# A change to a kernel

A Trainium2 kernel in Tile. Each change is traced through the code before it is run; then its result is given, and at the end why.

## The inputs

From the reference program:

~~~python
D_MODEL = 2048
BATCH = 1
SEQ = 512
DEPTH = 2
GRID_W = 64
CTX_LEN = 256
HEAD_DIM = 128
Q_BLOCK = 128
ROPE_BASE = 10000.0
EPS = 1e-6
NEG_INF = -1e30
A_HEADS = 8
A_QK_DIM = 64
A_V_DIM = 128
B_HEADS = 8
B_KV_HEADS = 2
WINDOW = 128
NBAND = (WINDOW + Q_BLOCK - 1) // Q_BLOCK
PAD = NBAND * Q_BLOCK
BAND = (2 * NBAND + 1) * Q_BLOCK
C_HEADS = 8
C_KV_HEADS = 2
D_HEADS = 8
D_Q_RANK = 512
D_KV_RANK = 256
D_NOPE = 128
D_ROPE = 64
D_V = 128
A_Q = A_HEADS * 2 * A_QK_DIM
A_K = A_HEADS * 2 * A_QK_DIM
A_V = A_HEADS * A_V_DIM
A_IN = A_Q + A_K + A_V
B_Q = B_HEADS * HEAD_DIM
B_K = B_KV_HEADS * HEAD_DIM
B_V = B_KV_HEADS * HEAD_DIM
B_IN = B_Q + B_K + B_V
C_Q = C_HEADS * HEAD_DIM
C_K = C_KV_HEADS * HEAD_DIM
C_V = C_KV_HEADS * HEAD_DIM
C_IN = C_Q + C_K + C_V
D_IN = D_Q_RANK + D_KV_RANK + D_ROPE
MIX_WIDTH = A_HEADS * A_V_DIM + B_HEADS * HEAD_DIM
EVEN_IN = A_IN + B_IN + MIX_WIDTH
ODD_IN = C_IN + D_IN + MIX_WIDTH
N_EVEN = (DEPTH + 1) // 2
N_ODD = DEPTH // 2
def setup_inputs(seed: int = 0) -> dict:
    key = jax.random.key(seed)
    ks = jax.random.split(key, 23)
    n = lambda k, shape, s: jax.random.normal(k, shape, jnp.float32) * s
    gain = lambda k, shape: 1.0 + 0.02 * jax.random.normal(k, shape, jnp.float32)
    return {
        "x": n(ks[0], (BATCH, SEQ, D_MODEL), 1.0),
        "c": n(ks[1], (BATCH, D_MODEL), 1.0),
        "ctx": n(ks[2], (BATCH, CTX_LEN, D_MODEL), 1.0),
        "c_ctx": n(ks[3], (D_MODEL,), 1.0),
        "w_mod": n(ks[4], (DEPTH, D_MODEL, 3 * D_MODEL), 0.5 * D_MODEL ** -0.5),
        "b_mod": n(ks[5], (DEPTH, 3 * D_MODEL), 0.01),
        "norm_g": gain(ks[6], (DEPTH, D_MODEL)),
        "w_o": n(ks[7], (DEPTH, MIX_WIDTH, D_MODEL), MIX_WIDTH ** -0.5),
        "final_g": gain(ks[8], (D_MODEL,)),
        "e_w_in": n(ks[9], (N_EVEN, D_MODEL, EVEN_IN), D_MODEL ** -0.5),
        "a_lam_q1": n(ks[10], (N_EVEN, A_QK_DIM), 0.1),
        "a_lam_k1": n(ks[11], (N_EVEN, A_QK_DIM), 0.1),
        "a_lam_q2": n(ks[12], (N_EVEN, A_QK_DIM), 0.1),
        "a_lam_k2": n(ks[13], (N_EVEN, A_QK_DIM), 0.1),
        "a_sub_g": gain(ks[14], (N_EVEN, A_V_DIM)),
        "b_sink": n(ks[15], (N_EVEN, B_HEADS), 1.0),
        "o_w_in": n(ks[16], (N_ODD, D_MODEL, ODD_IN), D_MODEL ** -0.5),
        "c_q_g": gain(ks[17], (N_ODD, HEAD_DIM)),
        "c_k_g": gain(ks[18], (N_ODD, HEAD_DIM)),
        "d_q_a_g": gain(ks[19], (N_ODD, D_Q_RANK)),
        "d_kv_a_g": gain(ks[20], (N_ODD, D_KV_RANK)),
        "d_w_q_b": n(ks[21], (N_ODD, D_Q_RANK, D_HEADS * (D_NOPE + D_ROPE)), D_Q_RANK ** -0.5),
        "d_w_kv_b": n(ks[22], (N_ODD, D_KV_RANK, D_HEADS * (D_NOPE + D_V)), D_KV_RANK ** -0.5),
    }
def setup_inputs(seed=0):
    import zlib
    import numpy as np
    out = dict(_drawn_inputs(seed))
    spreads = {}
    factors = {'b_mod': 8.0,
     'norm_g': 8.0,
     'final_g': 23.87,
     'a_lam_q1': 8.0,
     'a_lam_k1': 3.508,
     'a_lam_q2': 200.0,
     'a_lam_k2': 3.92,
     'a_sub_g': 8.0,
     'b_sink': 8.0,
     'c_q_g': 8.0,
     'c_k_g': 8.0,
     'd_q_a_g': 8.0,
     'd_kv_a_g': 8.0,
     'd_w_q_b': 5.155}
    for name, (base, spread) in spreads.items():
        noise = np.random.default_rng([zlib.crc32(name.encode()), seed]).standard_normal(out[name].shape)
        drawn = base * np.exp(spread * noise) if base else spread * noise
        out[name] = __import__('jax').numpy.asarray(drawn.astype(out[name].dtype))
    for name, factor in factors.items():
        out[name] = (out[name] * factor).astype(out[name].dtype)
    return out
~~~

## The kernel

This version passes the check below. Parts that the changes do not touch are left out, as marked.

~~~python
# ... lines 1 to 3 stand in the diff
import concourse.tile as tile
from concourse import mybir
from concourse._compat import with_exitstack
F32 = mybir.dt.float32
F32R = mybir.dt.float32r
AF = mybir.ActivationFunctionType
ALU = mybir.AluOpType
AX = mybir.AxisListType
PSUM = bass.MemoryType.PSUM
DRAM = bass.MemoryType.DRAM
P = 128
D_MODEL = 2048
NCH = D_MODEL // P
SEQ = 512
CTX = 256
TOK = SEQ + CTX
EPS = 1e-6
NEG = -1e30
GRID_W = 64
A_Q0, A_K0, A_V0 = 0, 1024, 2048
B_Q0, B_K0, B_V0 = 3072, 4096, 4352
E_G0 = 4608
C_Q0, C_K0, C_V0 = 0, 1024, 1280
D_CQ0, D_CKV0, D_KPE0 = 1536, 2048, 2304
O_G0 = 2432
LAM_INIT = 0.2
V_C, V_CC, V_NG, V_SUB, V_CQ, V_CK, V_QA, V_KVA, V_FG = 0, 16, 32, 64, 65, 66, 67, 71, 73
NV1 = 89
@with_exitstack
def trunk_kernel(ctx: ExitStack, tc: tile.TileContext, T):
    nc = tc.nc
    out = T["out"]
    const = ctx.enter_context(tc.tile_pool(name="const", bufs=1))
    hp = ctx.enter_context(tc.tile_pool(name="hp", bufs=32))
    wp = ctx.enter_context(tc.tile_pool(name="wp", bufs=4))
    sm = ctx.enter_context(tc.tile_pool(name="sm", bufs=6))
    dr = ctx.enter_context(tc.tile_pool(name="dr", bufs=1, space=DRAM))
    psj = ctx.enter_context(tc.tile_pool(name="psj", bufs=3, space=PSUM))
    pss = ctx.enter_context(tc.tile_pool(name="pss", bufs=1, space=PSUM))
    pst = ctx.enter_context(tc.tile_pool(name="pst", bufs=2, space=PSUM))
    pso = ctx.enter_context(tc.tile_pool(name="pso", bufs=1, space=PSUM))
    att = ExitStack()
    sp = {}
    for nme, bufs in (("s3", 11), ("tm", 3), ("ep", 3), ("pp", 1)):
        sp[nme] = att.enter_context(tc.tile_pool(name=nme, bufs=bufs))
    def sbanks():
        return pss.tile([P, 1024], F32, tag="S", name="S")
    def slot(name):
        return sp["s3"].tile([P, TOK], F32, tag="s3", name=name)
    def slotr(name):
        return sp["s3"].tile([P, TOK], F32R, tag="s3", name=name)
    def oslot(name):
        return sp["s3"].tile([P, TOK], F32, tag="o", name=name, bufs=2)
    def sgslot(name):
        return sp["s3"].tile([P, TOK], F32, tag="sg", name=name, bufs=2)
    def tmp(name):
        return sp["tm"].tile([P, TOK], F32, tag="tmp", name=name)
    def hslot(name, dt=F32R):
        return hp.tile([P, TOK], dt, tag="hT", name=name)
    x1d = [dr.tile([P, SEQ], F32, name=f"x1d{j}") for j in range(NCH)]
    xad = [dr.tile([P, TOK], F32, name=f"xad{j}") for j in range(NCH)]
    yd = [[dr.tile([P, TOK], F32, name=f"yd{l}_{j}") for j in range(NCH)] for l in range(2)]
    sgd = [dr.tile([P, SEQ], F32, name=f"sgd{j}") for j in range(8)]
    vrow = sp["ep"].tile([P, TOK], F32, name="e")[:, 0:2 * P]
# ... lines 68 to 72 left out
    ident = identr.bitcast(F32)
# ... lines 74 to 77 left out
    tp = pst.tile([P, 512], F32, name="T")
    nc.tensor.transpose(out=tp[:, :NV1], in_=vrow[:NV1, 0:P], identity=ident[:NV1, :NV1])
    nc.vector.tensor_copy(vcol, tp[:, :NV1])
    tp = pst.tile([P, 512], F32, name="T")
# ... lines 82 to 96 left out
    def mod_finish(l, k0, nk, src, nv=2):
# ... lines 98 to 105 left out
    def mod_first(k):
        acc = pst.tile([P, 512], F32, name="T")
        for sec in range(2):
            at = 0
            while at < NCH:
                if sec == 0 and k < 14:
                    n = min(6, NCH - at)
                    raw = hslot("mraw0", F32)
                elif (at > 0) == (sec > 0):
                    n = 8
                    raw = wp.tile([P, 1024], F32, name="mraw", bufs=2)
                else:
                    n = 8
                    raw = sp["pp"].tile([P, 6, 256], F32, tag="ptl" if (k % 2 if k < 14 else sec) else "pth", name="mraw1")
                    raw = raw.rearrange("p a b -> p (a b)")
                rv = raw[:, :n * P].rearrange("p (k c) -> p k c", k=n)
                last_raw[0] = nc.sync.dma_start(raw[:, :n * P], T["wm0"][k, sec][:, at * P:(at + n) * P])
                for i in range(n):
                    j = (at + i) % 4
                    nc.tensor.matmul(acc[32 * j:32 * j + 32, P * sec:P * sec + P], lhsT=sil[:, at + i, :],
                                     rhs=rv[:, i, :], start=(at + i < 4), stop=(at + i >= NCH - 4),
                                     tile_position=(0, 32 * j))
                at += n
                if sec == 0 or at < NCH:
                    yield
        asb = sp["ep"].tile([P, TOK], F32, name="e")[:, 0:256]
        nc.scalar.copy(asb, acc[:, :256])
        mp = acc[:, 256:260].rearrange("p (s v) -> p s v", s=2)
        for sec in range(2):
            nc.tensor.matmul(mp[:, sec, :], lhsT=asb[:, P * sec:P * sec + P], rhs=sel, start=True, stop=True)
        for sec in range(2):
            mod_finish(0, k + NCH * (1 - sec), 1, mp[:, sec:sec + 1, :])
        yield
    def mod_later(l, b, nv, behind=None):
        macc = sm.tile([P, 2, 512], F32, name="macc", bufs=1)
        for r in range(8):
            raw = wp.tile([P, 1024], F32, name="mraw", bufs=2)
            rv = raw.rearrange("p (k c) -> p k c", k=2)
            with tc.issue_after(behind.ins) if behind is not None else nullcontext():
                nc.sync.dma_start(raw, T["wm1"][b + 4 if l else b - 8, r])
            for i in range(2):
                for v in range(nv):
                    sc = silc[:, 16 * v + 2 * r + i:16 * v + 2 * r + i + 1]
                    if r == 0 and i == 0:
                        nc.scalar.mul(macc[:, v, :], rv[:, i, :], sc)
                    elif v == 1:
                        nc.scalar.mul(rv[:, i, :], rv[:, i, :], sc)
                        nc.gpsimd.tensor_tensor(macc[:, v, :], macc[:, v, :], rv[:, i, :], op=ALU.add)
# ... lines 154 to 161 stand in the diff
                at = 4 * i + 2 * v
                nc.tensor.matmul(mp[:, at:at + 2], lhsT=macc[:, v, 128 * i:128 * i + 128],
                                 rhs=ones[:, 0:2], start=True, stop=True)
        mod_finish(l, 4 * b, 4, mp[:, 0:16].rearrange("p (a v o) -> p a v o", v=2, o=2)[:, :, 0:nv, 0], nv)
        yield
    def shift(l, k, v):
        return modc[l][:, k, v:v + 1]
    def ascale(l, k, v):
        return modc[l][:, NCH + k, v:v + 1]
    def gatec(l, k, v):
        return modc[l][:, 2 * NCH + k, v:v + 1]
    hT = []
    last_x = None
    def later():
        for b in range(8, 12):
            yield from mod_later(0, b, 2)
        for b in (4, 5, 6, 7, 0, 1, 2, 3):
            yield from mod_later(1, b, 2)
        for b in range(8, 12):
            yield from mod_later(1, b, 1, last_x)
# ... lines 182 to 188 stand in the diff
    def sub(o, a, h):
        nc.vector.tensor_tensor(o, a, h.bitcast(F32), op=ALU.subtract)
    def spread_to(dst, cols, ts):
        for i, t in enumerate(ts):
            nc.tensor.matmul(dst[:, P * i:P * i + P], lhsT=cols[:, 2 * t:2 * t + 1].broadcast_to([P, P]), rhs=ident,
                             start=True, stop=True)
    def spread(cols, dst):
        for ts in ((0, 1, 2, 3), (4, 5)):
            tp = psj.tile([P, 512], F32, name="J")
            spread_to(tp, cols, ts)
            nc.vector.tensor_copy(dst[:, P * ts[0]:P * ts[-1] + P], tp[:, :P * len(ts)])
    def jbank():
        return psj.tile([P, 512], F32, name="J")
    def tbank():
        return pst.tile([P, 512], F32, name="T")
    def rstd_cols(accs, ts, dim, name, bank=jbank):
        mp = bank()
        steps = [(a, t) for a in accs for t in ts]
        for i, (a, t) in enumerate(steps):
            nc.tensor.matmul(mp[:, 2 * t:2 * t + 2], lhsT=a[:, P * t:P * t + P], rhs=ones[:, 0:2],
                             start=(i == 0), stop=(i == len(steps) - 1))
        rs = sm.tile([P, 12], F32, name=name, bufs=2)
        n = 2 * len(ts)
        nc.scalar.activation(rs[:, :n], mp[:, :n], AF.Sqrt, bias=epsc, scale=1.0 / dim)
        nc.vector.reciprocal(rs[:, :n], rs[:, :n])
        return rs
    def wsplit(rv, nk):
        res = []
        for k0 in range(0, nk, 4):
            n = min(4, nk - k0)
            wh = wp.tile([P, 4, P], F32R, name="wh", bufs=4)
            wl = wp.tile([P, 4, P], F32R, name="wl", bufs=4)
            nc.scalar.copy(wh[:, :n, :], rv[:, k0:k0 + n, :])
            sub(wl[:, :n, :], rv[:, k0:k0 + n, :], wh[:, :n, :])
            res += [(wh[:, i, :], wl[:, i, :]) for i in range(n)]
        return res
    def wraw(w, col, k0, nk, raw=None):
        if raw is None:
            raw = wp.tile([P, 1024], F32, name="wraw", bufs=3)
        nc.sync.dma_start(raw[:, :nk * P], w[col // P][:, k0 * P:(k0 + nk) * P])
        return raw[:, :nk * P].rearrange("p (k c) -> p k c", k=nk)
    def mm_step(lat, cx, wk, xk, first, last, opens=True, closes=True, at=(0, 512)):
        wh, wl = wk
        xh, xl = xk
        regs = [(lat, *at)] + ([(cx, 512, 768)] if cx is not None else [])
        for o, c0, c1 in regs:
            nc.tensor.matmul(o, lhsT=wh, rhs=xh[:, c0:c1], start=first and (opens or o is lat), stop=False)
            nc.tensor.matmul(o, lhsT=wh, rhs=xl[:, c0:c1], start=False, stop=False)
        for o, c0, c1 in regs:
            nc.tensor.matmul(o, lhsT=wl, rhs=xh[:, c0:c1], start=False, stop=last and (closes or o is lat))
    def proj(w, col, xs=None, lat_only=False, at=(0, 512)):
        xs = hT if xs is None else xs
        n = len(xs)
        lat = psj.tile([P, 512], F32, name="J")[:, :at[1] - at[0]]
        cx = None if lat_only else psj.tile([P, 512], F32, name="J")[:, :256]
        for k0 in range(0, n, 8):
            nk = min(8, n - k0)
            ws = wsplit(wraw(w, col, k0, nk), nk)
            for i in range(nk):
                mm_step(lat, cx, ws[i], xs[k0 + i], k0 + i == 0, k0 + i == n - 1, at=at)
        return lat, cx
    xT = []
    ss = sp["ep"].tile([P, TOK], F32, name="e")
    for k in range(NCH):
# ... lines 253 to 255 left out
        sq = ss if k == 0 else sp["ep"].tile([P, TOK], F32, name="e")
# ... lines 257 to 260 left out
    rs0 = sp["ep"].tile([P, TOK], F32, name="e")
# ... lines 262 to 274 left out
    nlam = const.tile([P, 1], F32, name="nlam")
    nc.vector.scalar_tensor_tensor(nlam, lam2[:, 1:2], -LAM_INIT, lam2[:, 0:1], op0=ALU.add, op1=ALU.subtract)
    subc = const.tile([P, 1], F32, name="subc")
    nc.vector.tensor_scalar(subc, vcol[:, V_SUB:V_SUB + 1], 0.5 * (1.0 - LAM_INIT), None, op0=ALU.mult)
    cs = {}
    def load_cs(dim):
        for nme in ("cos", "sin"):
            t = const.tile([P, SEQ], F32, tag=nme, name=f"{nme}{dim}")
            nc.sync.dma_start(t, T[f"{nme}{dim}"])
            cs[nme] = t
# ... lines 285 to 288 left out
    halves = ((0, 0, 512), (1, 512, 768))
    def make_h(l, k, xk, rs, xn, first):
        (nc.gpsimd if k % 3 else nc.vector).tensor_tensor(xn, xk, rs, op=ALU.mult)
        h = hslot(f"h{l}_{k}")
        lo = hslot(f"l{l}_{k}")
        for v, c0, c1 in halves:
            a = ascale(l, k, v) if first == "norm" else 1.0
            nc.scalar.activation(h[:, c0:c1], xn[:, c0:c1], AF.Identity, bias=shift(l, k, v), scale=a)
        for v, c0, c1 in halves:
# ... lines 298 to 308 left out
    o_start = pso.tile([P, 512], F32, name="O")
    start_cols = (A_K0, A_Q0, A_V0, E_G0)
    start_ps = [(psj.tile([P, 512], F32, name="J") if i < 3 else o_start, s_start[:, 256 * i:256 * i + 256])
                for i in range(4)]
    hs = [None] * NCH
    ws4 = [None] * 4
    for k in range(2):
        for _ in mod_first(k):
# ... lines 317 to 320 left out
        for i, (lat, cx) in enumerate(start_ps):
            if k % 4 == 0:
                raw = sm.tile([P, 2, 512], F32, name="macc", bufs=1).rearrange("p a b -> p (a b)") if i == 3 else None
# ... lines 324 to 326 left out
        for _ in nxt:
# ... lines 328 to 330 left out
    xT = None
    hT.extend(hs)
    def rope(r, dim):
        cos, sin = cs["cos"], cs["sin"]
# ... lines 335 to 342 left out
        return sp["ep"].tile([P, TOK], F32, tag="e", name=name)
    def roped(pl, pc, dim, mk=tmp):
        r = mk("r")
        nc.scalar.copy(r[:, :512], pl)
        if pc is not None:
            nc.scalar.copy(r[:, 512:768], pc)
        rope(r, dim)
        return r
    def q_stacks(r, n, mk):
        qa, qb = mk("qa"), mk("qb")
        nc.scalar.copy(qa[0:64, :n], r[0:64, :n])
        nc.scalar.copy(qb[64:128, :n], r[64:128, :n])
        sub(qa[64:128, :n], r[0:64, :n], qa[0:64, :n])
        sub(qb[0:64, :n], r[64:128, :n], qb[64:128, :n])
        return qa, qb
    def k_stacks(r, mk):
        res = []
        for m in range(2):
            rows = slice(64 * m, 64 * m + 64)
            h, lo = mk("kh"), mk("kl")
            for o in (64 * m, 64 - 64 * m):
                nc.scalar.copy(h[o:o + 64, :], r[rows, :])
            for o in (64 * m, 64 - 64 * m):
                sub(lo[o:o + 64, :], r[rows, :], h[rows, :])
            res.append((h, lo))
        return res
    def split(r, n, mk, name):
        h, lo = mk(name + "h"), mk(name + "l")
        nc.scalar.copy(h[:, :n], r[:, :n])
        sub(lo[:, :n], r[:, :n], h[:, :n])
        return h, lo
    def v_tokens(pl, pc, mk, mke=tmp):
        ev = mke("ev")
        nc.scalar.copy(ev[:, :512], pl)
        nc.scalar.copy(ev[:, 512:768], pc)
        vh, vl = mk("vh"), mk("vl")
        for c0, c1 in ((0, 512), (512, 768)):
            tp = psj.tile([P, 512], F32, name="J")
            for c in range(c0, c1, 128):
                nc.tensor.transpose(out=tp[:, c - c0:c - c0 + 128], in_=ev[:, c:c + 128], identity=ident)
            nc.scalar.copy(vh[:, c0:c1], tp[:, :c1 - c0])
            sub(vl[:, c0:c1], tp[:, :c1 - c0], vh[:, c0:c1])
        return vh, vl
    def silu2(pl, pc, mk):
        sg = mk("sg")
        for ps, c0, c1 in ((pl, 0, 512), (pc, 512, 768)):
            if ps is None:
                continue
            th = tmp("th")
            nc.scalar.activation(th[:, :c1 - c0], ps, AF.Tanh, scale=0.5)
            nc.vector.scalar_tensor_tensor(sg[:, c0:c1], th[:, :c1 - c0], 1.0, ps, op0=ALU.add, op1=ALU.mult)
        return sg
    def scores(passes, lo, hi, masks=()):
        S = sbanks()
        n = len(passes)
        for i, (q, k) in enumerate(passes):
            nc.tensor.matmul(S[:, 256:512], lhsT=q, rhs=k[:, 512:768], start=(i == 0), stop=(i == n - 1))
        end = 512 + 128 * (hi - lo)
        if hi > lo:
            for i, (q, k) in enumerate(passes):
                nc.tensor.matmul(S[:, 512:end], lhsT=q, rhs=k[:, 128 * lo:128 * hi], start=(i == 0),
                                 stop=(i == n - 1 and not masks))
            for i, (blk, m) in enumerate(masks):
                at = 512 + 128 * (blk - lo)
                nc.tensor.matmul(S[:, at:at + 128], lhsT=identr, rhs=trir[:, 128 * m:128 * m + 128], start=False,
                                 stop=(i == len(masks) - 1))
        return S[:, 256:end]
    def softmax(S, scale, neg, sink=None):
        n = S.shape[-1]
        mc = sm.tile([P, 1], F32, name="mc")
        nc.vector.reduce_max(mc, S, axis=AX.X)
        nb = sm.tile([P, 1], F32, name="nb")
        if sink is not None:
            nc.vector.tensor_scalar(nb, mc, neg, nsink[:, sink:sink + 1], op0=ALU.mult, op1=ALU.min)
        else:
            nc.vector.tensor_scalar(nb, mc, neg, None, op0=ALU.mult)
        e = sp["ep"].tile([P, TOK], F32, name="e")[:, :n]
        r = sm.tile([P, 1], F32, name="rd")
        den = sm.tile([P, 1], F32, name="den")
        nc.scalar.activation(e, S, AF.Exp, bias=nb, scale=scale, accum_out=den)
        if sink is not None:
            es = sm.tile([P, 1], F32, name="es")
            nc.scalar.activation(es, sinkc[:, sink:sink + 1], AF.Exp, bias=nb)
            nc.vector.tensor_tensor(den, den, es, op=ALU.add)
        nc.vector.reciprocal(r, den)
        return e, r
    def p_tiles():
        return (sp["pp"].tile([P, 6, 256], F32R, name="pth"), sp["pp"].tile([P, 6, 256], F32R, name="ptl"))
    def p_pieces(nb):
        return [(0, nb)] if nb <= 2 else [(0, 2), (2, nb)]
    def p_transpose(e, pt, u):
        nb = e.shape[-1] // 128
        for b0, b1 in p_pieces(nb):
            tp = pst.tile([P, 512], F32, name="T")
            for b in range(b0, b1):
                nc.tensor.transpose(out=tp[:, 128 * (b - b0):128 * (b - b0) + 128],
                                    in_=e[:, 128 * b:128 * b + 128], identity=ident)
            tv = tp[:, :128 * (b1 - b0)].rearrange("p (b q) -> p b q", q=128)
            ph, pl = (t[:, b0:b1, 128 * u:128 * u + 128] for t in pt)
            nc.scalar.copy(ph, tv)
            sub(pl, tv, ph)
    def av(o, vh, vl, pt, blocks):
        cols = [slice(128 * kb, 128 * kb + 128) for kb in blocks]
        steps = []
        for b0, b1 in p_pieces(len(blocks)):
            for i in range(b0, b1):
                steps += [(vh, 0, i), (vl, 0, i)]
            steps += [(vh, 1, i) for i in range(b0, b1)]
        for n, (v, part, i) in enumerate(steps):
            nc.tensor.matmul(o, lhsT=v[:, cols[i]], rhs=pt[part][:, i, :], start=(n == 0), stop=(n == len(steps) - 1))
    def passes3(qh, ql, kh, kl, t):
# ... lines 454 to 550 stand in the diff
        return split(y, n, hslot, "y")
    ys = []
# ... lines 553 to 559 stand in the diff
        nc.sync.dma_start(x1d[j], nx[:, :512])
        if j == 0:
            sq = acc1
            nc.scalar.square(acc1, nx)
        else:
            sq = tmp("sq")
            nc.scalar.square(sq, nx)
        for v, c0, c1 in halves:
            nc.vector.tensor_scalar(nx[:, c0:c1], nx[:, c0:c1], ascale(1, j, v), None, op0=ALU.mult)
        nc.sync.dma_start(xad[j], nx)
        if 0 < j < NCH - 1:
            nc.gpsimd.tensor_tensor(acc1, acc1, sq, op=ALU.add)
        if j == NCH - 2:
            warm = sm.tile([P, 1], F32, name="warm", bufs=1)
# ... lines 574 to 592 stand in the diff
    s_start = sbanks()
    odd_cols = (C_K0, C_V0, C_Q0)
    odd_ps = [(psj.tile([P, 512], F32, name="J"), s_start[:, 256 * i:256 * i + 256] if i < 2 else None)
              for i in range(3)]
    for k in range(NCH):
        xk = slot("xk")
        last_x = nc.sync.dma_start(xk, xad[k])
        hT[k] = make_h(1, k, xk, rs1, tmp("xn"), "mod")
        for i, (lat, cx) in enumerate(odd_ps):
            if k % 4 == 0:
                ws4[i] = wsplit(wraw(w, odd_cols[i], k, 4), 4)
            mm_step(lat, cx, ws4[i][k % 4], hT[k], k == 0, k == NCH - 1, opens=(i % 2 == 0), closes=(i % 2 == 1))
    def both_signs(cols, f):
        v = cols[:, :8].rearrange("p (t s) -> p t s", s=2)
        for i, g in ((0, f), (1, -f)):
            nc.vector.tensor_scalar(v[:, :, i], v[:, :, i], g, None, op0=ALU.mult)
    def full_attend(kfn, vh, vl, scale_of, sg=None):
        O = pso.tile([P, 512], F32, name="O")
        for pi in range(2):
            pt = p_tiles()
            for u in range(2):
                t = 2 * pi + u
                e, rd = softmax(scores(kfn(t), 0, 4), *scale_of(t))
                nc.vector.tensor_scalar(e, e, rd, None, op0=ALU.mult)
                p_transpose(e, pt, u)
            av(O[:, 256 * pi:256 * pi + 256], vh, vl, pt, KEYS)
        o = oslot("oC")
        if sg is None:
            nc.scalar.mul(o[:, :512], O, 0.5)
        else:
            nc.vector.scalar_tensor_tensor(o[:, :512], O, 0.5, sg[:, :512], op0=ALU.mult, op1=ALU.mult)
        return o
    SC192 = float(192 ** -0.5)
    ckv, cq, dqs = [], [], []
    def d_lowrank():
        for i in range(2):
            pl, pc = proj(w, D_CKV0 + 128 * i)
            t = slot("ckv")
            nc.scalar.copy(t[:, :512], pl)
            nc.scalar.copy(t[:, 512:768], pc)
            ckv.append(t)
        acc = tmp("sq")
        nc.scalar.square(acc, ckv[0])
        sq = tmp("sq")
        nc.scalar.square(sq, ckv[1])
        cols = rstd_cols((acc, sq), range(6), 256, "rsx", tbank)
        for ts in ((0, 1, 2, 3), (4, 5)):
            mp = tbank()
            spread_to(mp, cols, ts)
            c0, c1 = P * ts[0], P * ts[-1] + P
# ... lines 643 to 646 left out
        for i in range(4):
            pl, _ = proj(w, D_CQ0 + 128 * i, lat_only=True)
# ... lines 649 to 652 left out
            else:
                sq = tmp("sq")
# ... lines 655 to 660 left out
    for g in range(2):
        pl, pc = proj(w, C_K0 + 128 * g) if g else odd_ps[0]
        sq = tmp("sq")
# ... lines 664 to 670 left out
        rs = rstd_cols((sq,), range(6), P, "rsx", bank)
        for ts in ((0, 1, 2, 3), (4, 5)):
            mp = bank()
            spread_to(mp, rs, ts)
            c0, c1 = P * ts[0], P * ts[-1] + P
            nc.vector.tensor_tensor(kn[:, c0:c1], kn[:, c0:c1], mp[:, :c1 - c0], op=ALU.mult)
        rope(kn, 128)
        kh, kl = split(kn, TOK, slotr, "k")
        vh, vl = v_tokens(*(proj(w, C_V0 + 128 * g) if g else odd_ps[1]), slotr)
        for hh in range(4):
# ... lines 681 to 683 left out
            pl, _ = proj(w, C_Q0 + 128 * h, lat_only=True) if h else odd_ps[2]
            sq = tmp("sq")
            nc.scalar.square(sq[:, :512], pl)
            ev = tmp("ev")
# ... lines 688 to 694 left out
            sg = silu2(*proj(w, O_G0 + 128 * h, lat_only=True), sgslot)
# ... lines 696 to 698 left out
            sg = silu2(*proj(w, O_G0 + 128 * (8 + h), lat_only=True), sgslot)
# ... lines 700 to 708 left out
        ws = wsplit(wraw(wq, 128 * (8 + p2), 0, 4), 4)
        ps = psj.tile([P, 512], F32, name="J")
# ... lines 711 to 715 left out
        h, lo = mk(name + "h"), mk(name + "l")
        for ps, c0, c1 in regs:
# ... lines 718 to 721 left out
        raw = wp.tile([P, 1024], F32, name="wraw", bufs=3)
        rv = raw.rearrange("p (k c) -> p k c", k=2)
        nc.sync.dma_start(raw, wkv[p2])
        ws = []
        for k in range(2):
            wh = wp.tile([P, 4, P], F32R, name="wh", bufs=4)
            wl = wp.tile([P, 4, P], F32R, name="wl", bufs=4)
# ... lines 729 to 732 left out
        cx = psj.tile([P, 512], F32, name="J")
        ks = []
        for u in range(2):
            lat = psj.tile([P, 512], F32, name="J")
# ... lines 737 to 741 left out
            bank = psj.tile([P, 512], F32, name="J")
# ... lines 743 to 758 left out
    for p2 in range(4):
        qa, qb = d_pe(p2)
        ks, vs = d_kv(p2)
# ... lines 762 to 777 left out
    early = [wp.tile([P, 1024], F32, name="mraw", bufs=2) for _ in range(2)]
# ... lines 779 to 781 left out
    ys = []
    wo = T["wo"][1]
    three = [psj.tile([P, 512], F32, name="J") for _ in range(3)]
# ... lines 785 to 791 left out
    fp = ctx.enter_context(tc.tile_pool(name="fp", bufs=3, reuse_waits="tile"))
# ... lines 793 to 801 left out
        pl = proj(wo, 128 * j, xs=ys, lat_only=True, at=(c0, c1))[0] if j > 2 else three[j]
# ... lines 803 to 806 left out
        sq = acc2
# ... lines 808 to 812 left out
        tp = pst.tile([P, 512], F32, name="T")
# ... lines 814 to 820 left out
        ts = range((c1 - c0) // P)
# ... lines 822 to 833 left out
    for c0, c1 in ((0, 256), (256, 512)):
# ... lines 835 to 844 left out
    res = {"xT": np.concatenate([g["x"][0].T, g["ctx"][0].T], axis=1).reshape(NCH, P, TOK)}
# ... lines 846 to 863 left out
    col = (tok % GRID_W).astype(np.float32)
    ang = np.concatenate([row[:, None] * inv[None], col[:, None] * inv[None]], axis=-1)
    cos = np.cos(ang).astype(np.float32).T
    sin = np.sin(ang).astype(np.float32).T
# ... lines 868 to 886 left out
    arrays, T = {}, {}
# ... lines 888 to 894 left out
        T[name] = nc.dram_tensor(f"in_{name}_dram", a.shape, F32, kind="ExternalInput").ap()
# ... lines 896 to 900 left out
~~~

## The check

Each version is built for the chip and then run in the instruction-level simulator with its race detector on. The run must end, and the outputs must be finite and agree with the reference within bounds. A version can fail by a data race, a semaphore race, a deadlock, NaN or inf, wrong values, a read of memory that it has not written, or a refusal by the build. The simulator fills memory that was never written with NaN and refuses most reads of bytes that still belong to an earlier tile. Tile gives a tile its slot at its first write; tiles of one tag take their slots in the order in which the code first writes them, while other ready work may be reordered; a deadlock over slots is found when the kernel is built.

## Change 1, to the kernel above

~~~diff
--- before.py
+++ after.py
@@ -1,3 +1,4 @@
+from collections import deque
 from contextlib import ExitStack, nullcontext
 import numpy as np
 import concourse.bass as bass
@@ -154,8 +155,7 @@
                     else:
                         nc.vector.scalar_tensor_tensor(macc[:, v, :], rv[:, i, :], sc, macc[:, v, :],
                                                        op0=ALU.mult, op1=ALU.add)
-            if r < 7:
-                yield
+            yield
         mp = psj.tile([P, 512], F32, name="J")
         for i in range(4):
             for v in range(nv):
@@ -182,7 +182,7 @@
     bg = later()
     due = [0.0, 0]
     def tick(n):
-        due[0] = due[0] + n if last_x is not None else min(due[0] + n, 96)
+        due[0] = due[0] + n if last_x is not None else min(due[0] + n, 108)
         while due[1] + 1 <= due[0]:
             due[1] += 1
             next(bg, None)
@@ -454,97 +454,254 @@
         c = slice(128 * t, 128 * t + 128)
         return [(qh[:, c], kh), (ql[:, c], kh), (qh[:, c], kl)]
     KEYS = [4, 5, 0, 1, 2, 3]
-    def a_attend(qa, qb, ka, kb, vh, vl):
-        t_all = oslot("oA")
-        for reg, pairs, n in ((512, ((4, 5),), 256), (0, ((0, 1), (2, 3)), 512)):
-            O = pso.tile([P, 512], F32, name="O")
+    stored = [None]
+    def finish(l, j, t_all, sg, n):
+        nc.gpsimd.tensor_tensor(t_all[:, :n], t_all[:, :n], sg[:, :n], op=ALU.mult)
+        stored[0] = nc.sync.dma_start(yd[l][j][:, :n], t_all[:, :n])
+    class Op:
+        def __init__(self, fn, cost, deps=()):
+            self.fn, self.cost, self.deps, self.t = fn, cost, deps, None
+        def ready(self):
+            return max([d.t + lat for d, lat in self.deps], default=0.0)
+    class Block:
+        def __init__(self, col, then):
+            self.col, self.then, self.t = col, then, None
+    clock = [0.0]
+    def part(o, wk, x, c0, c1, first, last):
+        wh, wl = wk
+        xh, xl = x
+        nc.tensor.matmul(o, lhsT=wh, rhs=xh[:, c0:c1], start=first, stop=False)
+        nc.tensor.matmul(o, lhsT=wh, rhs=xl[:, c0:c1], start=False, stop=False)
+        nc.tensor.matmul(o, lhsT=wl, rhs=xh[:, c0:c1], start=False, stop=last)
+    def pace(k, rate=0.09):
+        due[0] = min(due[0] + rate, 108)
+        if due[1] + 1 <= due[0] and (due[1] % 9 != 8 or 4 <= k < 12):
+            due[1] += 1
+            next(bg, None)
+    def steps(blocks):
+        halves = [(b, k0) for b in blocks for k0 in (0, 8)]
+        got = {}
+        for i, (b, k0) in enumerate(halves):
+            for m in (i, i + 1):
+                if m < len(halves) and m not in got:
+                    got[m] = wsplit(wraw(w, halves[m][0].col, halves[m][1], 8), 8)
+            ws = got[i]
+            if k0 == 0:
+                b.lat = psj.tile([P, 512], F32, name="J")
+            for k in range(k0, k0 + 8):
+                part(b.lat, ws[k - k0], hT[k], 0, 512, k == 0, k == NCH - 1)
+                if k == 1:
+                    b.cx = psj.tile([P, 512], F32, name="J")[:, :256]
+                cs_ = () if k == 0 else (0, 1) if k == 1 else (k,)
+                for c in cs_:
+                    part(b.cx, ws[c - k0], hT[c], 512, 768, c == 0, c == NCH - 1)
+                pace(k)
+                clock[0] += .684 + .351 * len(cs_)
+                if k == NCH - 1:
+                    b.then(b.lat, b.cx)
+                    b.t = clock[0]
+                yield
+    def weave(tracks, fill):
+        while any(tracks):
+            heads = [t[0] for t in tracks if t and all(d.t is not None for d, _ in t[0].deps)]
+            op = next((o for o in heads if o.ready() <= clock[0]), None)
+            if op is None:
+                if next(fill, False) is not False:
+                    continue
+                op = min(heads, key=Op.ready)
+                clock[0] = max(clock[0], op.ready())
+            next(t for t in tracks if t and t[0] is op).popleft()
+            op.fn()
+            clock[0] += op.cost
+            op.t = clock[0]
+        for _ in fill:
+            pass
+    track_s, track_t, track_v = deque(), deque(), deque()
+    def v_op(st, blk, lat):
+        def go():
+            st["v"] = st["vh"], st["vl"] = slotr("vh"), slotr("vl")
+            for c0, c1 in ((0, 512), (512, 768)):
+                tp = tbank()
+                for c in range(c0, c1, 128):
+                    nc.tensor.transpose(out=tp[:, c - c0:c - c0 + 128], in_=st["ev"][:, c:c + 128], identity=ident)
+                nc.scalar.copy(st["vh"][:, c0:c1], tp[:, :c1 - c0])
+                sub(st["vl"][:, c0:c1], tp[:, :c1 - c0], st["vh"][:, c0:c1])
+        op = Op(go, .65, [(blk, lat)])
+        track_v.append(op)
+        return op
+    def ev_of(st, mke=tmp):
+        def go(pl, pc):
+            st["ev"] = ev = mke("ev")
+            nc.scalar.copy(ev[:, :512], pl)
+            nc.scalar.copy(ev[:, 512:768], pc)
+        return go
+    def a_ops(h, st, kdep, qdep, vop, gdep):
+        prev = None
+        ends = {}
+        regs = ((512, ((4, 5),), 256), (0, ((0, 1), (2, 3)), 512))
+        for reg, pairs, n in regs:
             for pi, pr in enumerate(pairs):
-                pt = p_tiles()
                 for u, t in enumerate(pr):
                     c = slice(128 * t, 128 * t + 128)
                     lo, hi = (0, 4) if t < 4 else (4, 4)
-                    e1, r1 = softmax(scores([(qa[:, c], k) for k in ka], lo, hi), 0.125, -0.125)
-                    e2, r2 = softmax(scores([(qb[:, c], k) for k in kb], lo, hi), 0.125, -0.125)
-                    nc.vector.tensor_tensor(r2, r2, nlam, op=ALU.mult)
-                    nc.vector.tensor_scalar(e2, e2, r2, None, op0=ALU.mult)
-                    nc.vector.scalar_tensor_tensor(e1, e1, r1, e2, op0=ALU.mult, op1=ALU.add)
-                    p_transpose(e1, pt, u)
-                av(O[:, 256 * pi:256 * pi + 256], vh, vl, pt, KEYS if reg == 0 else KEYS[:2])
-            ov = t_all[:, reg:reg + n]
-            nc.scalar.copy(ov, O[:, :n])
-            sq = sp["ep"].tile([P, 512], F32, name="sqA", bufs=1)
-            nc.scalar.square(sq[:, :n], ov)
+                    big = t < 4
+                    busy = 4.4 if big else 2.8
+                    def s1(t=t, c=c, lo=lo, hi=hi):
+                        st["m1"] = softmax(scores([(st["q"][0][:, c], k) for k in st["k"][0]], lo, hi), 0.125, -0.125)
+                    def s2(t=t, c=c, lo=lo, hi=hi):
+                        e1, r1 = st["m1"]
+                        e2, r2 = softmax(scores([(st["q"][1][:, c], k) for k in st["k"][1]], lo, hi), 0.125, -0.125)
+                        nc.vector.tensor_tensor(r2, r2, nlam, op=ALU.mult)
+                        nc.vector.tensor_scalar(e2, e2, r2, None, op0=ALU.mult)
+                        nc.vector.scalar_tensor_tensor(e1, e1, r1, e2, op0=ALU.mult, op1=ALU.add)
+                        st["e", t] = e1
+                    def tr(u=u, t=t):
+                        if u == 0:
+                            st["pt"] = p_tiles()
+                        p_transpose(st["e", t], st["pt"], u)
+                    cost = .69 if big else .24
+                    a = Op(s1, cost, [prev] if prev else [(kdep, 13.0), (qdep, 13.0)])
+                    b = Op(s2, cost, [(a, busy)])
+                    track_s.extend((a, b))
+                    prev = (b, busy)
+                    tdeps = [(b, 7.4 if big else 4.8)]
+                    if u == 0 and "av" in ends:
+                        tdeps.append((ends["av"], 0.0))
+                    T_ = Op(tr, .65 if big else .22, tdeps)
+                    track_t.append(T_)
+                def avs(reg=reg, pi=pi, n=n, last=pi == len(pairs) - 1):
+                    if pi == 0:
+                        st["O"] = pso.tile([P, 512], F32, name="O")
+                        if reg:
+                            st["o"] = oslot("oA")
+                    O = st["O"]
+                    av(O[:, 256 * pi:256 * pi + 256], *st["v"], st["pt"], KEYS if reg == 0 else KEYS[:2])
+                    if last:
+                        ov = st["o"][:, reg:reg + n]
+                        nc.scalar.copy(ov, O[:, :n])
+                        st["sq"] = sp["ep"].tile([P, 512], F32, name="sqA", bufs=1)
+                        nc.scalar.square(st["sq"][:, :n], ov)
+                ends["av"] = Op(avs, 2.1 if reg == 0 else .7, [(T_, 2.4), (vop, 3.0)])
+                track_t.append(ends["av"])
             ts = range(n // P)
-            rs = rstd_cols((sq,), ts, P, "rsA", tbank)
-            mp = tbank()
-            spread_to(mp, rs, ts)
-            nc.vector.scalar_tensor_tensor(ov, ov, subc, mp[:, :n], op0=ALU.mult, op1=ALU.mult)
-        return t_all
-    def finish(l, j, t_all, sg, n):
-        nc.gpsimd.tensor_tensor(t_all[:, :n], t_all[:, :n], sg[:, :n], op=ALU.mult)
-        nc.sync.dma_start(yd[l][j][:, :n], t_all[:, :n])
-    for h in range(8):
-        first = (lambda i, col: start_ps[i]) if h == 0 else (lambda i, col: proj(w, col + 128 * h))
-        mk = etile if h == 0 else tmp
-        r = roped(*first(0, A_K0), 64)
-        ka, kb = k_stacks(r, slotr)
-        tick(.4 if h else 0)
-        r = roped(*first(1, A_Q0), 64, mk)
-        qa, qb = q_stacks(r, TOK, slotr)
-        tick(.4 if h else 0)
-        vh, vl = v_tokens(*first(2, A_V0), slotr, mk)
-        tick(.4 if h else 0)
-        o = a_attend(qa, qb, ka, kb, vh, vl)
-        sg = silu2(*first(3, E_G0), sgslot)
-        tick(.4 if h else 0)
-        finish(0, h, o, sg, TOK)
-    load_cs(128)
-    SC128 = float(128 ** -0.5)
-    def b_attend(pr, qs, kh, kl, vh, vl, sgs=None):
-        outs = [oslot(f"oB{u}") for u in range(2)]
+            def n1(ts=ts):
+                st["rs"] = rstd_cols((st["sq"],), ts, P, "rsA", tbank)
+            def n2(ts=ts, reg=reg, n=n):
+                mp = tbank()
+                spread_to(mp, st["rs"], ts)
+                ov = st["o"][:, reg:reg + n]
+                nc.vector.scalar_tensor_tensor(ov, ov, subc, mp[:, :n], op0=ALU.mult, op1=ALU.mult)
+                if reg == 0:
+                    finish(0, h, st["o"], st["sg"], TOK)
+            x = Op(n1, .23 * len(ts), [(ends["av"], 2.6)])
+            y = Op(n2, .23 * len(ts), [(x, 3.6)] + ([(gdep, 0.0)] if reg == 0 else []))
+            ends["n2"] = y
+            track_t.extend((x, y))
+    def b_ops(pr, st, qdeps, kdep, vop, gdeps, last):
+        prev = None
+        prev_av = None
         for t in (0, 1, 4, 5, 2, 3):
             if t < 4:
                 lo, hi = max(0, t - 1), min(4, t + 2)
                 masks = ([(t - 1, 0)] if t > 0 else []) + ([(t + 1, 1)] if t < 3 else [])
             else:
                 lo, hi, masks = 4, 4, []
-            pt = p_tiles()
+            nb = 2 + hi - lo
             for u, h in enumerate(pr):
-                e, rd = softmax(scores(passes3(*qs[u], kh, kl, t), lo, hi, masks), SC128, -SC128, sink=h)
-                nc.vector.tensor_scalar(e, e, rd, None, op0=ALU.mult)
-                p_transpose(e, pt, u)
-            O = pso.tile([P, 512], F32, name="O")
-            av(O[:, :256], vh, vl, pt, [4, 5] + list(range(lo, hi)))
-            for u in range(2):
+                def s(t=t, u=u, h=h, lo=lo, hi=hi, masks=masks):
+                    e, rd = softmax(scores(passes3(*st["q", h], *st["k"], t), lo, hi, masks), SC128, -SC128, sink=h)
+                    nc.vector.tensor_scalar(e, e, rd, None, op0=ALU.mult)
+                    st["e", t, u] = e
+                def tr(t=t, u=u):
+                    if u == 0:
+                        st["pt"] = p_tiles()
+                    p_transpose(st["e", t, u], st["pt"], u)
+                busy = 2.9 + .3 * (nb - 2)
+                a = Op(s, .35 + .2 * (nb - 2), [prev] if prev else [(kdep, 13.0)] + [(q, 13.0) for q in qdeps])
+                track_s.append(a)
+                prev = (a, busy)
+                T_ = Op(tr, .11 * nb, [(a, busy + 2.4)] + ([(prev_av, 0.0)] if prev_av and u == 0 else []))
+                track_t.append(T_)
+            def avs(t=t, lo=lo, hi=hi):
+                if t == 0:
+                    st["o"] = [oslot(f"oB{u}") for u in range(2)]
+                O = pso.tile([P, 512], F32, name="O")
+                av(O[:, :256], *st["v"], st["pt"], [4, 5] + list(range(lo, hi)))
                 c = slice(128 * t, 128 * t + 128)
-                if sgs is None:
-                    nc.scalar.mul(outs[u][:, c], O[:, 128 * u:128 * u + 128], 0.5)
-                else:
-                    nc.vector.scalar_tensor_tensor(outs[u][:, c], O[:, 128 * u:128 * u + 128], 0.5, sgs[u][:, c],
-                                                   op0=ALU.mult, op1=ALU.mult)
-        return outs
-    for g in range(2):
-        r = roped(*proj(w, B_K0 + 128 * g), 128)
-        kh, kl = split(r, TOK, slotr, "k")
-        tick(3.5)
-        vh, vl = v_tokens(*proj(w, B_V0 + 128 * g), slotr)
-        tick(3.5)
-        for p2 in range(2):
-            pr = (4 * g + 2 * p2, 4 * g + 2 * p2 + 1)
-            qs = []
-            for h in pr:
-                r = roped(*proj(w, B_Q0 + 128 * h), 128)
-                qs.append(split(r, TOK, slotr, "q"))
-                tick(3.5 * (pr[1] != 7))
-            gates = [lambda h=h: silu2(*proj(w, E_G0 + 128 * (8 + h)), sgslot) for h in pr]
-            if pr[1] == 7:
-                outs = b_attend(pr, qs, kh, kl, vh, vl, [g() for g in gates])
-                continue
-            outs = b_attend(pr, qs, kh, kl, vh, vl)
+                for u, h in enumerate(pr):
+                    o = st["o"][u]
+                    if not last:
+                        nc.scalar.mul(o[:, c], O[:, 128 * u:128 * u + 128], 0.5)
+                    else:
+                        nc.vector.scalar_tensor_tensor(o[:, c], O[:, 128 * u:128 * u + 128], 0.5, st["sg", h][:, c],
+                                                       op0=ALU.mult, op1=ALU.mult)
+            prev_av = Op(avs, .35 * nb, [(T_, 2.2), (vop, 3.0)] + ([(prev_av, 1.6)] if prev_av else [])
+                         + ([(g, 0.0) for g in gdeps] if last else []))
+            track_t.append(prev_av)
+        def fin():
             for u, h in enumerate(pr):
-                sg = gates[u]()
-                tick(3.5)
-                finish(0, 8 + h, outs[u], sg, TOK)
+                finish(0, 8 + h, st["o"][u], st["sg", h], TOK)
+        if not last:
+            track_t.append(Op(fin, 0.0, [(prev_av, 0.0)] + [(g, 0.0) for g in gdeps]))
+    def gate_block(c, st, key="sg"):
+        def then(pl, pc):
+            st[key] = silu2(pl, pc, sgslot)
+        return Block(E_G0 + 128 * c, then)
+    SC128 = float(128 ** -0.5)
+    start = Op(None, 0.0)
+    start.t = 0.0
+    blocks = []
+    stA = [{} for _ in range(8)]
+    ka_kb = lambda r: k_stacks(r, slotr)
+    def a_in(h):
+        st = stA[h]
+        def q_then(pl, pc):
+            st["q"] = q_stacks(roped(pl, pc, 64), TOK, slotr)
+        def k_then(pl, pc):
+            st["k"] = k_stacks(roped(pl, pc, 64), slotr)
+        return [Block(A_Q0 + 128 * h, q_then), Block(A_K0 + 128 * h, k_then), Block(A_V0 + 128 * h, ev_of(st))]
+    st = stA[0]
+    st["k"] = k_stacks(roped(*start_ps[0], 64, etile), slotr)
+    st["q"] = q_stacks(roped(*start_ps[1], 64, etile), TOK, slotr)
+    ev_of(st, etile)(*start_ps[2])
+    st["sg"] = silu2(*start_ps[3], sgslot)
+    a_ops(0, st, start, start, v_op(st, start, 2.0), start)
+    for h in range(1, 8):
+        qb_, kb_, vb_ = a_in(h)
+        g = gate_block(h, stA[h])
+        blocks += [qb_, kb_, vb_, g]
+        a_ops(h, stA[h], kb_, qb_, v_op(stA[h], vb_, 2.6), g)
+    stB = [{} for _ in range(4)]
+    kv = [{} for _ in range(2)]
+    def bq(h):
+        st = stB[h // 2]
+        def then(pl, pc):
+            st["q", h] = split(roped(pl, pc, 128), TOK, slotr, "q")
+        return Block(B_Q0 + 128 * h, then)
+    def bk(g):
+        def then(pl, pc):
+            if g == 0:
+                load_cs(128)
+            kv[g]["k"] = split(roped(pl, pc, 128), TOK, slotr, "k")
+        return Block(B_K0 + 128 * g, then)
+    kbs = [bk(g) for g in range(2)]
+    vbs = [Block(B_V0 + 128 * g, ev_of(kv[g])) for g in range(2)]
+    qbs = [bq(h) for h in range(8)]
+    gbs = [gate_block(8 + h, stB[h // 2], ("sg", h)) for h in range(8)]
+    blocks += [kbs[0], qbs[0], vbs[0], qbs[1], gbs[0], gbs[1], qbs[2], qbs[3],
+               gbs[2], gbs[3], kbs[1], qbs[4], vbs[1], qbs[5], gbs[4], gbs[5], qbs[6], qbs[7], gbs[6], gbs[7]]
+    vops = [v_op(kv[g], vbs[g], 2.6) for g in range(2)]
+    class Both(dict):
+        def __init__(self, a, b):
+            self.a, self.b = a, b
+        def __getitem__(self, key):
+            return self.b[key] if key in ("k", "v") else self.a[key]
+        def __setitem__(self, key, x):
+            self.a[key] = x
+    for p2 in range(4):
+        pr = (2 * p2, 2 * p2 + 1)
+        g = p2 // 2
+        b_ops(pr, Both(stB[p2], kv[g]), [qbs[h] for h in pr], kbs[g], vops[g], [gbs[h] for h in pr], p2 == 3)
     def load_y(l, j, n):
         y = tmp("yin")
         nc.sync.dma_start(y[:, :n], yd[l][j][:, :n])
@@ -553,7 +710,8 @@
     acc1 = slot("acc")
     def out_chunk(j, pl, pc):
         res = slot("res")
-        nc.sync.dma_start(res, T["xT"][j])
+        with tc.issue_after(stored[0].ins):
+            nc.sync.dma_start(res, T["xT"][j])
         nx = slot("nx")
         nc.vector.scalar_tensor_tensor(nx[:, :512], pl, gatec(0, j, 0), res[:, :512], op0=ALU.mult, op1=ALU.add)
         nc.vector.scalar_tensor_tensor(nx[:, 512:768], pc, gatec(0, j, 1), res[:, 512:768], op0=ALU.mult, op1=ALU.add)
@@ -574,19 +732,31 @@
             nc.scalar.activation(warm, sq[:, 0:1], AF.Sqrt)
         return sq
     wo = T["wo"][0]
-    two = [psj.tile([P, 512], F32, name="J") for _ in range(3)]
-    for k in range(NCH):
-        ys.append(load_y(0, k, TOK) if k < 14 else split(outs[k - 14], TOK, hslot, "y"))
-        for j in range(2):
-            if k % 8 == 0:
-                ws4[j] = wsplit(wraw(wo, 128 * j, k, 8), 8)
-            mm_step(two[j], two[2][:, 256 * j:256 * j + 256], ws4[j][k % 8], ys[k], k == 0, k == NCH - 1,
-                    opens=(j == 0), closes=(j == 1))
+    two = []
+    def two_steps(ks):
+        for k in ks:
+            if not two:
+                two.extend(psj.tile([P, 512], F32, name="J") for _ in range(3))
+            ys.append(load_y(0, k, TOK) if k < 14 else split(stB[3]["o"][k - 14], TOK, hslot, "y"))
+            for j in range(2):
+                if k % 8 == 0:
+                    ws4[j] = wsplit(wraw(wo, 128 * j, k, 8), 8)
+                mm_step(two[j], two[2][:, 256 * j:256 * j + 256], ws4[j][k % 8], ys[k], k == 0, k == NCH - 1,
+                        opens=(j == 0), closes=(j == 1))
+                clock[0] += 1.035
+                yield
+    def fill():
+        yield from steps(blocks)
+        yield from two_steps(range(14))
+    with tc.manual_schedule(engines={mybir.EngineType.PE}):
+        weave((track_v, track_t, track_s), fill())
+        for _ in two_steps((14, 15)):
+            pass
     for j in range(NCH):
         pl, pc = proj(wo, 128 * j, xs=ys) if j > 1 else (two[j], two[2][:, 256 * j:256 * j + 256])
         sq = out_chunk(j, pl, pc)
-        tick(2)
-    tick(96 - due[1])
+        tick(2.6)
+    tick(108 - due[1])
     w = T["ow"]
     rs1 = etile("rs1")
     spread(rstd_cols((acc1, sq), range(6), D_MODEL, "rsx"), rs1)
~~~

### Trace

1. The diff, in order.
   - Import of `deque`.
   - `mod_later`: `if r < 7: yield` becomes a plain `yield`. That makes 9 yields per block, and 12 blocks before `last_x` is set, so 108. `tick` is capped at 108.
   - `a_attend`, `b_attend` and their head loops are replaced by `Op`, `Block`, `steps`, `weave`, `v_op`, `a_ops` and `b_ops`. Tags touched include `s3` (11 slots), `tmp` (3), `e` (3), `pth`/`ptl` (1 each), `sg` (2), `o` (2). PSUM tags: `J` (3), `S` (1), `T` (2), `O` (1).
   - `v_tokens` used J banks; the new `v_op` uses `tbank()`, tag `T`.
   - `out_chunk`: the residual load is placed behind the last `yd` store.
   - The first two output chunks become the generator `two_steps`. The whole weave runs under `tc.manual_schedule(engines={mybir.EngineType.PE})`.
   - `tick(2)` becomes `tick(2.6)`, and the final drain goes to 108.

2. The yield count. Blocks 8 to 11 of layer 0 plus eight of layer 1 give 12 blocks. Each yields 8 times in the loop and once after `mod_finish`: 12 x 9 = 108, which matches the constant. In `pace`, `due[1] % 9 != 8` holds back only the ninth call of a block, the one that takes a J bank, until `4 <= k < 12`. At that time `lat` and `cx` of the current block hold two J banks, so the third is free once the previous block is drained. This closes.

3. Names and closures. `a_in` binds `st` per call, and `s1`, `s2`, `tr` and `avs` bind the loop values as defaults. `st` in `a_ops` is the parameter. In `Both`, the key `("q", h)` is not in `("k", "v")`, so it goes to `stB`, where `bq` writes it. `"v"` goes to `kv[g]`, where `v_op` writes it. `avs` reads `st["pt"]` after both `tr` ops, and the next `tr` with `u == 0` depends on `ends["av"]`. `weave` takes an op only when its dependencies have a `t`. No read precedes its write in code order.

4. Operands. `part` repeats the three matmuls of `mm_step` with `start` only on the first, each bank holding one group. `v_op` transposes fp32 into a T bank, and ScalarE and VectorE read it. `finish` uses GpSimd on SBUF tiles only. By the Trainium skill GpSimd cannot touch PSUM, and it does not do so here.

5. Slots of tag `s3` around heads 0 and 1. In code order the first writes are k0 (4 tiles), q0 (2), v0 (2), then `q_then` of head 1 (2), `k_then` (4), and `v_op` of head 1 (2). The sum is 16 against 11 slots.
   - The 11th is the first tile of k1, so the other three of k1 need three released slots, and `vh`, `vl` of head 1 need the fourth and fifth.
   - Head 0's `st["q"][0]` (1 tile) and `st["k"][0]` (2 tiles) are read only by `s1`; `st["q"][1]` and `st["k"][1]` (3 tiles) only by `s2`.
   - v0 is read until head 0's last `av`.
   - So `vh` of head 1 cannot be written before head 0's last `s2` (t = 3) has run its matmuls.
   
   The question is which comes first in the PE order: `v_op` of head 1, or that `s2`.

6. The weave's clock, by hand. Fill steps cost .684 (k = 0), 1.386 (k = 1) and 1.035 otherwise.
   - Block q1: k = 1 ends at 2.07. `v_op` 0 (ready 2.0) ends at 2.72. k = 11 ends at 13.07, then `s1` t4 ends at 13.31. k = 14 ends at 16.415, `s2` t4 at 16.655. Block q1 ends at 17.69.
   - Block k1: `s1` t5 ends at 20.00, `tr` t4 at 22.29, `s2` t5 at 23.565, `s1` t0 at 27.36, `tr` t5 at 28.615. The small `av` ends at 32.42, `s2` t0 at 33.11, `n1` at 35.64. The block ends at 37.71.
   - `s1` t1 ends at 38.40. Block v1: k = 1 ends at 40.47, `n2` at 40.93, `tr` t0 at 41.58, `s2` t1 at 44.34, `s1` t2 at 50.205, `tr` t1 at 52.925, `s2` t2 at 55.685, `av` at 57.785. The block ends at 60.89.
   - `s1` t3 (ready 60.085) ends at 61.58, so `s2` t3 is ready at 65.98.
   - Gate block: k = 0 ends at 62.264, k = 1 at 63.65. Now `v_op` 1 is ready (60.89 + 2.6 = 63.49), and `tr` t2 is ready (55.685 + 7.4 = 63.085). The tracks are `(track_v, track_t, track_s)`, so `v_op` 1 is emitted first and `tr` t2 second. `s2` t3 is emitted at 65.98 or later.
   
   The margin is over 2 units, so rounding does not change it.

7. What these three ops hold. `v_op` 1 takes two T banks: `tp` for columns 0 to 512 and `tp` for 512 to 768. The first is released only after `nc.scalar.copy(st["vh"][:, c0:c1], ...)` and the `sub` into `vl`. `tr` t2 calls `p_transpose`, which takes `pst.tile([P, 512], F32, name="T")`: a third T tile with `bufs=2`. Its first transpose needs the first `tp` back. That needs `vh`, the 15th tile of tag `s3`.
   - After `s1` t3 three slots are released, exactly enough for k1's last three tiles (8 + 2 + 4 = 14 = 11 + 3).
   - The 15th needs `s2` t3 of head 0.
   - `s2` t3 follows `tr` t2 in the PE's written order.
   
   The cycle is: `tr` t2 waits for T, T for the copy into `vh`, `vh` for a slot, the slot for `s2` t3, and `s2` t3 stands behind `tr` t2 on the PE.

8. Ways out. Could another `s3` tile be free? `hslot`, `oslot`, `sgslot`, `tmp` and `etile` have other tags, and the list `("s3", 11)` is unchanged. Could v0 go earlier? Its last `av` follows `tr` t3, which is later still. Could the PE take `s2` t3 ahead of `tr` t2? Without a fixed order it could: with e1 of t2 still held, two of the three `e` slots remain for t3. The block runs under `manual_schedule` for PE, whose name and the whole design of `weave` say that matmuls keep the written order, and the Trainium skill says that MATMULs start and complete in program order. The builder's own code for that call is not printed, which leaves some doubt.

9. The remaining places. `finish` stores the sum before `load_y` reads `yd`; Tile tracks these tiles. `two_steps(range(14))` loads `yd` while later heads may be unfinished. For k up to 13 the `fin` op of pairs 0 to 2 must be emitted before the load is traced, and `fill` runs ahead whenever no op is ready. After the last gate block, pair 3 still has its attention left, and pair 2's `fin` waits on the track before it. Twelve earlier `y` chunks of about 2 units each lie between, so the risk is small, and it comes later than step 7 in any case.

10. Weighing. The old loop computed each head's attention after its own `v_tokens`, in J banks, with no fixed PE order. The new order puts head 1's V transposes, which hold both T banks, ahead of head 0's transpose and last score pass, which must run to free the slot. That cycle is made of slots and would be met while building. The forecast is a deadlock; the doubt is how strictly the manual PE order is kept.

Verdict before the run: it deadlocks (chance of passing: 30 in 100).

### Result

The version deadlocked.

~~~text
DeadlockException: Deadlock detected!
Tile cos128_8486 (needed by I-8487, InstDMACopy from kernel.py::283) is waiting for a slot of tag 'cos' of pool 'const' (bufs=1); all of that tag's slots are held by cos64_1743.
Tile sin128_8488 (needed by I-8489, InstDMACopy from kernel.py::283) is waiting for a slot of tag 'sin' of pool 'const' (bufs=1); all of that tag's slots are held by sin64_1745.
Tile macc_3499 (needed by I-3502, InstActivation from kernel.py::151) is waiting for a slot of tag 'macc' (without tag= or offset=, a tile's tag is its name) of pool 'sm' (bufs=1); all of that tag's slots are held by macc_1916.
Tile mraw_3843 (needed by I-3844, InstDMACopy from kernel.py::146) is waiting for a slot of tag 'mraw' (without tag= or offset=, a tile's tag is its name) of pool 'wp' (bufs=2); all of that tag's slots are held by mraw_3500, mraw_3681.
Tile wh_2630 (needed by I-2632, InstTensorCopy from kernel.py::221) is waiting for a slot of tag 'wh' (without tag= or offset=, a tile's tag is its name) of pool 'wp' (bufs=4); all of that tag's slots are held by wh_2345, wh_2349, wh_2490, wh_2494.
Tile T_2528 (needed by I-2529, InstMatmult from kernel.py::438) is waiting for a slot of tag 'T' (without tag= or offset=, a tile's tag is its name) of pool 'pst' (bufs=2); all of that tag's slots are held by T_2514, T_2521.
Tile vh_2512 (needed by I-2519, InstTensorCopy from kernel.py::527) is waiting for a slot of tag 's3' of pool 's3' (bufs=11); all of that tag's slots are held by kh_1763, kh_2214, kh_2220, kl_1764, kl_2215, kl_2221, qa_1985, qb_1780, qb_1986, vh_1832, vl_1833.
Tile wraw_3090 (needed by I-3091, InstDMACopy from kernel.py::228) is waiting for a slot of tag 'wraw' (without tag= or offset=, a tile's tag is its name) of pool 'wp' (bufs=3); all of that tag's slots are held by wraw_2628, wraw_2775, wraw_2928.
If the tiles on a line above must be live at the same time, raise bufs= for their tag or give some of them another tag.
[cut]
~~~

## Trying a fix

Steps 6 to 8 found this: T_2514 and T_2521 belong to head 1's v_op, T_2528 to the following tr, and vh_2512 lacks a slot while qb_1780, kh_1763 and kl_1764 await head 0's last s2. v_op needs a dependency on the preceding head's last score pass.

~~~diff
--- before.py
+++ after.py
@@ -527,5 +527,5 @@
                 nc.scalar.copy(st["vh"][:, c0:c1], tp[:, :c1 - c0])
                 sub(st["vl"][:, c0:c1], tp[:, :c1 - c0], st["vh"][:, c0:c1])
-        op = Op(go, .65, [(blk, lat)])
+        op = Op(go, .65, [(blk, lat)] + ([(track_s[-1], 0.0)] if track_s else []))
         track_v.append(op)
         return op
@@ -702,4 +702,6 @@
         pr = (2 * p2, 2 * p2 + 1)
         g = p2 // 2
+        if p2 == 2:
+            vops[1].deps.append((track_s[-1], 0.0))
         b_ops(pr, Both(stB[p2], kv[g]), [qbs[h] for h in pr], kbs[g], vops[g], [gbs[h] for h in pr], p2 == 3)
     def load_y(l, j, n):
~~~

Head 1's `v_op` now follows `s2` t3, which frees three `s3` slots for its two tiles; `tr` t2 goes out earlier, at 64.30. The second edit guards the second B group likewise. Both new dependencies point to earlier passes, so `weave` gains no cycle. By hand, head 1's `tr` t4 still precedes `s1` t1, so three `e` slots suffice. The remaining risk is another fixed-order wait, in `tmp`, `J` or `sg`, that the first deadlock hid. Chance of passing: 66 in 100.

The patched version passed the check.

The pass confirms that the first deadlock is gone and hid no second one; the patched version was not run on a chip. The patch cures the order and gives up only `v_op` ahead of the preceding last `s2`. The hunk for `vops[1]` had no run alone, so it is not proven. For A heads 2 to 7, `v_op` also needs a slot of the V tiles two heads back, whose last `av` only the clock places earlier. One statement of the fix needs correcting. By the weave's clock the patched `tr` t2 goes out at 63.65, and 64.30 is when it ends. For the `e` slots, the tiles of head 1's t4, t5 and t0 fill all three until its `tr` t4. By hand it does precede `s2` t0.

## Why change 1 failed

The rule is that an instruction in a fixed engine order may wait, directly or through other tiles, only for slots whose releasing reads neither stand behind it in that order nor wait on anything behind it. It follows from Tile's slots by first write, together with the PE order that `manual_schedule` is inferred to keep, with which the message agrees. Before the change, each head's attention was written before the next head's `v_tokens`, and that call was absent.

On a chip. The build stops while the instructions are being ordered, so no program exists and nothing reaches a chip.

The trace in hindsight. The forecast of a deadlock was right, by the right cause. Step 6 decided it: `v_op` 1 is emitted at 63.65 and the t = 2 transpose at 64.30, against 65.98 at the earliest for the last `s2`. The margin of over 2 units holds for `v_op` 1; the transpose leads by 1.68. Steps 5 and 7 hold as well.

One wording is false: step 9 says that `finish` stores a sum, but it stores a product (`op=ALU.mult`), which does not touch the forecast. Step 8's reading of `manual_schedule` was inferred from its name, and the result supports it. Step 9's doubt about `load_y` after `fin` was not reached in the failing version; the patched version's run met no fault there.

To carry over. When a change fixes the PE's order and moves one head's tile-producing work ahead of another head's remaining reads, count the shared tag's slots at that point. Check that no PE instruction written before the releasing reads waits, even through a PSUM bank, on a tile that needs the slot they free.
